# Conformer block tail and start-up: the last convolution chunk's PSUM banks, layer-norm hand-off, parameter copies and first weight split rearranged

A Trainium2 kernel in raw Bass, reviewed for correctness before it was run.

## The reference

~~~python
import math
import jax, jax.numpy as jnp
from jax import lax
import numpy as np
D_MODEL = 2048
BATCH = 1
SEQ = 256
DEPTH = 2
N_MIXERS = 2
RMS_EPS = 1e-6
LN_EPS = 1e-5
CONV_WIDTH = 31
DA_HEADS = 8
DA_HEAD_DIM = D_MODEL // (2 * DA_HEADS)
DA_V_DIM = 2 * DA_HEAD_DIM
ROPE_THETA = 500000.0
ROT_DIM = DA_HEAD_DIM // 4
Q_BLOCK = 128
D_FF = 5504
FFN_CONV_WIDTH = 3
N_CONF = (DEPTH + 1) // 2
N_ATTN = DEPTH // 2
kernel_name = "hybrid_conformer_diffattn_convffn"
def rms_norm(x, g):
    xf = x.astype(jnp.float32)
    y = xf * lax.rsqrt(jnp.mean(xf * xf, axis=-1, keepdims=True) + RMS_EPS)
    return y.astype(x.dtype) * g
def layer_norm(x, g, b):
    xf = x.astype(jnp.float32)
    mu = jnp.mean(xf, axis=-1, keepdims=True)
    var = jnp.mean(jnp.square(xf - mu), axis=-1, keepdims=True)
    y = (xf - mu) * lax.rsqrt(var + LN_EPS)
    return y.astype(x.dtype) * g + b
def causal_dwconv(x, w, b):
    k = w.shape[0]
    c = x.shape[-1]
    y = lax.conv_general_dilated(
        x, w[:, None, :].astype(x.dtype), window_strides=(1,),
        padding=[(k - 1, 0)], dimension_numbers=("NWC", "WIO", "NWC"),
        feature_group_count=c)
    return y + b
def partial_rope(x, positions):
    half = ROT_DIM // 2
    inv_freq = ROPE_THETA ** (-jnp.arange(half, dtype=jnp.float32) / half)
    ang = positions.astype(jnp.float32)[..., None] * inv_freq
    cos = jnp.cos(ang)[:, :, None, :]
    sin = jnp.sin(ang)[:, :, None, :]
    xr = x[..., :ROT_DIM].astype(jnp.float32)
    x1, x2 = xr[..., :half], xr[..., half:]
    rot = jnp.concatenate([x1 * cos - x2 * sin, x2 * cos + x1 * sin], axis=-1)
    return jnp.concatenate([rot.astype(x.dtype), x[..., ROT_DIM:]], axis=-1)
def conformer_conv(x, w_in, b_in, dw, dw_b, ln_g, ln_b, w_out, b_out):
    h = x @ w_in + b_in
    a, gate = jnp.split(h, 2, axis=-1)
    h = a * jax.nn.sigmoid(gate)
    h = causal_dwconv(h, dw, dw_b)
    h = jax.nn.silu(layer_norm(h, ln_g, ln_b))
    return h @ w_out + b_out
def diff_attention(x, positions, w_qkv, lq1, lk1, lq2, lk2, subln_g, w_o, layer_idx):
    b, s, _ = x.shape
    qkv = x @ w_qkv
    q, k, v = jnp.split(qkv, [2 * DA_HEADS * DA_HEAD_DIM, 4 * DA_HEADS * DA_HEAD_DIM], axis=-1)
    q = q.reshape(b, s, 2 * DA_HEADS, DA_HEAD_DIM)
    k = k.reshape(b, s, 2 * DA_HEADS, DA_HEAD_DIM)
    v = v.reshape(b, s, DA_HEADS, DA_V_DIM)
    q = partial_rope(q, positions) * (DA_HEAD_DIM ** -0.5)
    k = partial_rope(k, positions)
    lam_init = 0.8 - 0.6 * math.exp(-0.3 * layer_idx)
    lam = (jnp.exp(jnp.sum(lq1.astype(jnp.float32) * lk1.astype(jnp.float32)))
           - jnp.exp(jnp.sum(lq2.astype(jnp.float32) * lk2.astype(jnp.float32)))
           + lam_init)
    n_blk = s // Q_BLOCK
    q_blocks = q.reshape(b, n_blk, Q_BLOCK, 2 * DA_HEADS, DA_HEAD_DIM).transpose(1, 0, 2, 3, 4)
    key_idx = jnp.arange(s)
    neg = jnp.finfo(jnp.float32).min
    def one_block(args):
        qi, blk = args
        sc = jnp.einsum("bqhd,bkhd->bhqk", qi, k).astype(jnp.float32)
        q_idx = blk * Q_BLOCK + jnp.arange(Q_BLOCK)
        mask = key_idx[None, :] <= q_idx[:, None]
        sc = jnp.where(mask, sc, neg)
        p = jax.nn.softmax(sc, axis=-1).reshape(b, DA_HEADS, 2, Q_BLOCK, s)
        a = p[:, :, 0] - lam * p[:, :, 1]
        return jnp.einsum("bhqk,bkhe->bqhe", a.astype(v.dtype), v)
    o = lax.map(one_block, (q_blocks, jnp.arange(n_blk)))
    o = o.transpose(1, 0, 2, 3, 4).reshape(b, s, DA_HEADS, DA_V_DIM)
    o = rms_norm(o, subln_g) * (1.0 - lam_init)
    return o.reshape(b, s, DA_HEADS * DA_V_DIM) @ w_o
def conv_ffn(x, w_gate, w_up, dw, dw_b, w_down):
    g = causal_dwconv(x @ w_gate, dw, dw_b)
    return (jax.nn.silu(g) * (x @ w_up)) @ w_down
def setup_inputs(seed: int = 0) -> dict:
    key = jax.random.key(seed)
    ks = jax.random.split(key, 32)
    f32 = jnp.float32
    D, F = D_MODEL, D_FF
    def nrm(k, shape, scale):
        return jax.random.normal(k, shape, f32) * scale
    x = jax.random.normal(ks[0], (BATCH, SEQ, D), f32)
    positions = jnp.broadcast_to(jnp.arange(SEQ, dtype=jnp.int32)[None, :], (BATCH, SEQ))
    return {
        "x": x,
        "positions": positions,
        "norm_mix": 1.0 + nrm(ks[1], (DEPTH, D), 0.01),
        "norm_ffn": 1.0 + nrm(ks[2], (DEPTH, D), 0.01),
        "norm_final": 1.0 + nrm(ks[3], (D,), 0.01),
        "conv_w_in": nrm(ks[4], (N_CONF, D, 2 * D), D ** -0.5),
        "conv_b_in": nrm(ks[5], (N_CONF, 2 * D), 0.01),
        "conv_dw": nrm(ks[6], (N_CONF, CONV_WIDTH, D), CONV_WIDTH ** -0.5),
        "conv_dw_b": nrm(ks[7], (N_CONF, D), 0.01),
        "conv_ln_g": 1.0 + nrm(ks[8], (N_CONF, D), 0.01),
        "conv_ln_b": nrm(ks[9], (N_CONF, D), 0.01),
        "conv_w_out": nrm(ks[10], (N_CONF, D, D), D ** -0.5),
        "conv_b_out": nrm(ks[11], (N_CONF, D), 0.01),
        "attn_w_qkv": nrm(ks[12], (N_ATTN, D, 2 * DA_HEADS * DA_HEAD_DIM * 2 + DA_HEADS * DA_V_DIM), D ** -0.5),
        "attn_lq1": nrm(ks[13], (N_ATTN, DA_HEAD_DIM), 0.1),
        "attn_lk1": nrm(ks[14], (N_ATTN, DA_HEAD_DIM), 0.1),
        "attn_lq2": nrm(ks[15], (N_ATTN, DA_HEAD_DIM), 0.1),
        "attn_lk2": nrm(ks[16], (N_ATTN, DA_HEAD_DIM), 0.1),
        "attn_subln_g": 1.0 + nrm(ks[17], (N_ATTN, DA_V_DIM), 0.01),
        "attn_w_o": nrm(ks[18], (N_ATTN, DA_HEADS * DA_V_DIM, D), (DA_HEADS * DA_V_DIM) ** -0.5),
        "ffn_w_gate": nrm(ks[19], (DEPTH, D, F), D ** -0.5),
        "ffn_w_up": nrm(ks[20], (DEPTH, D, F), D ** -0.5),
        "ffn_dw": nrm(ks[21], (DEPTH, FFN_CONV_WIDTH, F), FFN_CONV_WIDTH ** -0.5),
        "ffn_dw_b": nrm(ks[22], (DEPTH, F), 0.01),
        "ffn_w_down": nrm(ks[23], (DEPTH, F, D), F ** -0.5),
    }
def reference(x, positions, norm_mix, norm_ffn, norm_final,
              conv_w_in, conv_b_in, conv_dw, conv_dw_b, conv_ln_g, conv_ln_b,
              conv_w_out, conv_b_out,
              attn_w_qkv, attn_lq1, attn_lk1, attn_lq2, attn_lk2, attn_subln_g, attn_w_o,
              ffn_w_gate, ffn_w_up, ffn_dw, ffn_dw_b, ffn_w_down):
    for i in range(DEPTH):
        h = rms_norm(x, norm_mix[i])
        j = i // N_MIXERS
        if i % N_MIXERS == 0:
            mix = conformer_conv(h, conv_w_in[j], conv_b_in[j], conv_dw[j], conv_dw_b[j],
                                 conv_ln_g[j], conv_ln_b[j], conv_w_out[j], conv_b_out[j])
        else:
            mix = diff_attention(h, positions, attn_w_qkv[j], attn_lq1[j], attn_lk1[j],
                                 attn_lq2[j], attn_lk2[j], attn_subln_g[j], attn_w_o[j], i)
        x = x + mix
        h = rms_norm(x, norm_ffn[i])
        x = x + conv_ffn(h, ffn_w_gate[i], ffn_w_up[i], ffn_dw[i], ffn_dw_b[i], ffn_w_down[i])
    return rms_norm(x, norm_final)
_drawn_inputs = setup_inputs
def setup_inputs(seed=0):
    import zlib
    import numpy as np
    out = dict(_drawn_inputs(seed))
    spreads = {}
    factors = {'norm_mix': 5.653,
     'norm_ffn': 6.009,
     'norm_final': 34.613,
     'conv_b_in': 5.719,
     'conv_ln_g': 5.95,
     'conv_ln_b': 5.543,
     'conv_b_out': 9.286,
     'attn_lq1': 64.0,
     'attn_lk1': 51.52,
     'attn_subln_g': 64.0,
     'ffn_dw_b': 8.0,
     'conv_dw_b': 6.0,
     'attn_lq2': 5.556,
     'attn_lk2': 6.058}
    for name, (base, spread) in spreads.items():
        noise = np.random.default_rng([zlib.crc32(name.encode()), seed]).standard_normal(out[name].shape)
        drawn = base * np.exp(spread * noise) if base else spread * noise
        out[name] = __import__('jax').numpy.asarray(drawn.astype(out[name].dtype))
    for name, factor in factors.items():
        out[name] = (out[name] * factor).astype(out[name].dtype)
    return out
~~~

## The kernel before

This version passed the check below.

Parts that the change does not touch are left out, as marked.

~~~python
from contextlib import ExitStack
import numpy as np
import concourse.bass as bass
from concourse import mybir
P = 128
F32 = mybir.dt.float32
F32R = mybir.dt.float32r
I32 = mybir.dt.int32
ALU = mybir.AluOpType
ACT = mybir.ActivationFunctionType
AX = mybir.AxisListType
HEADS = 8
ROPE_THETA = 500000.0
RMS_EPS = 1e-6
LN_EPS = 1e-5
LAMBDA_INIT = 0.8 - 0.6 * float(np.exp(-0.3))
X_PARTS = 4
STAGES = 4
PIECES = 4
BANKS = 4
BLOCK_TILES = 16
PI_INT = int("3243F6A8885A308D313198A2E03707344A4093822299F31D0082EFA98EC4E6C89", 16)
def two_pi_pieces(scale_log2, count=5, bits=13):
    top = PI_INT.bit_length()
    rest, out = PI_INT, []
# ... lines 26 to 75 left out
def trunk(nc, x_in, positions, norm_mix, norm_ffn, norm_final, conv_w_in, conv_b_in, conv_dw, conv_dw_b,
          conv_ln_g, conv_ln_b, conv_w_out, conv_b_out, attn_w_qkv, attn_lq1, attn_lk1, attn_lq2, attn_lk2,
          attn_subln_g, attn_w_o, ffn_w_gate, ffn_w_up, ffn_dw, ffn_dw_b, ffn_w_down, rope_rows, dft_rows, out):
    _, T, D = x_in.shape
    F = ffn_w_gate.shape[2]
    STACK = conv_dw.shape[0]
    TAPS = STACK // 3 - 1
    FTAPS = ffn_dw.shape[1]
    KD, KF, TB = D // P, F // P, T // P
    FPAD = FTAPS - 1
    HALF = (3 * (P + TAPS - 1) // 2 - 1) // 2
    ROWS = HALF + 1
    SCALE = float(P) ** -0.5
    ROT = 32
    assert T == 256 and TB == 2 and KD == 16 and D == HEADS * 2 * P and F % P == 0 and KF % 2 == 1
    WIDE = 4 * P
    KB = BLOCK_TILES // 4
    CH = D // WIDE
    ND = (KF + KB - 1) // KB
    NB = {"conv_in": KD // KB, "conv_out": KD // KB, "down0": ND, "v": KD // KB, "wo": KD // KB, "down1": ND}
    B, C = {}, {}
# ... lines 97 to 102 left out
    BLOCKS = blocks
    ORDER = {name: [(c, j) for c in range(2 * CH if name == "conv_in" else CH) for j in range(NB[name])] for name in NB}
# ... lines 105 to 108 left out
    ENDS = {name: {ORDER[name].index((c, NB[name] - 1)): c for c in range(CH)} for name in NB}
    SHORT = {B[name] + ND * c + ND - 1 for name in ("down0", "down1") for c in range(CH)}
# ... lines 111 to 114 left out
    CONSTS = 6
    TAP_TURNS = {6: (0, 1), 7: (2, 3, 4), 8: (5, 6, 7)}
# ... lines 117 to 119 left out
    GATE = {"up0": 0, "up1": KF}
    BATCH = 1
# ... lines 122 to 126 left out
    STAT = {name: n for n, name in enumerate(["input", "conv_out", "down0", "wo", "down1"])}
    with ExitStack() as ctx:
        def sb(name, shape, dt=F32, stack=ctx):
            return stack.enter_context(nc.sbuf_tensor("sb_" + name, shape, dt))
        def sem(name):
            return ctx.enter_context(nc.semaphore(name))
# ... lines 133 to 225 left out
        acc = ctx.enter_context(nc.psum_tensor("acc", [P, BANKS, 2 * T], F32))
        aux = ctx.enter_context(nc.psum_tensor("aux", [P, 4, 2 * T], F32))
# ... lines 228 to 280 left out
        def _(sp):
# ... lines 282 to 391 left out
            for b, scaled_rows, cols in pieces:
                sp.wait_ge(scaled_rows, 1)
                sp.dma_start(out_v[b][:, cols], resid[:, b, cols]).then_inc(stored, 16)
            sp.wait_ge(stored, 16 * len(pieces))
        @block.gpsimd
        def _(pool):
# ... lines 398 to 410 left out
            MAGIC = 1.5 * 2.0 ** 23
            PIECE_COUNT, SCALES = 5, (18, 9, 0)
# ... lines 413 to 435 left out
        def _(act):
            act.dma_start(rows_d[:, :], norm_mix.rearrange("l (c p) -> (l c) p", p=P)).then_inc(par_d_loaded, 16)
            act.dma_start(stage[:, 0, WIDE:2 * WIDE], conv_w_in[0][P:2 * P, D:D + WIDE]).then_inc(tile_landed[1], 16)
            def warm_up(func, at=0):
                nc.scalar.activation(warm[:, at:at + 1], const[:, 0:1], func)
            def hi(i, n, h):
                per, first = n
                size, off = columns(first)[h], h * columns(first)[0]
# ... lines 444 to 449 left out
                nc.scalar.activation(w_hi[:, (2 * first + h) % PIECES, 0:size],
                                     stage[:, first % STAGES, off:off + size], ACT.Copy).then_inc(hi_ready, 1)
            def hi_tile(q):
                act.wait_ge(tile_landed[q], 16)
                nc.scalar.activation(w_hi[:, 0, WIDE * q:WIDE * (q + 1)], stage[:, 0, WIDE * q:WIDE * (q + 1)],
                                     ACT.Copy).then_inc(hi_ready if q else first_hi, 1)
            def copy_corr(i, base_block, block_n, chunk_n, corr_n):
                act.wait_ge(pieces_done, 2 * 4 * i + 2 * (base_block + block_n) + 2)
                nc.scalar.activation(corr[:, chunk_n % BANKS, :], acc[:, chunk_n % BANKS, T:2 * T],
                                     ACT.Copy).then_inc(corr_ready, 1)
            def operand(i, dst, src, scale, oper):
                nc.scalar.activation(dst, src, ACT.Copy, scale=scale).then_inc(operand_hi, 1)
            def squares(n, c, unit0):
                for b in range(TB):
# ... lines 464 to 471 left out
            def x_hi(q, part=range(4)):
                for k in [4 * q + f for f in part]:
                    act.wait_ge(x_turned, k + 1)
                    operand(0, normed[:, k, 0:T], aux[:, k % BANKS, 0:T], par_d[:, k:k + 1], 0)
            def x_squares(q):
                for b in range(TB):
# ... lines 478 to 485 left out
            def glu_hi(c):
                for b in range(TB):
                    act.wait_ge(glu_ready, TB * c + b + 1)
                    if c:
                        act.wait_ge(forward_done, 4 * (c - 1) + 2 * b + 2)
                    nc.scalar.activation(glu_op[:, b, 0, :], value_t[b], ACT.Copy).then_inc(glu_high, 1)
            def prod_hi(c, b):
                if c:
                    if b == 0:
                        act.wait_ge(source_done, c)
                    else:
                        act.wait_ge(inverse_done, TB * c)
                for m in range(2):
                    act.wait_ge(prod_ready, 4 * c + 2 * b + m + 1)
                    if b == 0 and m == 0:
                        act.wait_ge(dw_bias_loaded, 16 * TB * (c + 1))
                    nc.scalar.activation(prod_op[0:ROWS, b, m, 0, :], prod[0:ROWS, 2 * b + m, :], ACT.Copy).then_inc(prod_high, 1)
            def keep_conv(c, b, banks):
                act.wait_ge(inverse_done, TB * c + b + 1)
                if (c, b) == (CH - 1, TB - 1):
                    act.wait_ge(conv_measured, TB * CH)
                nc.scalar.activation(conv[:, b, WIDE * c:WIDE * (c + 1)], banks[:, b, :], ACT.Copy).then_inc(conv_kept, 1)
            def taps_hi():
                act.wait_ge(taps_loaded, 16)
                act.wait_ge(dft_loaded, 16)
                nc.scalar.activation(kern_op[:, :, :], dft_in[0:STACK, 6:8, :], ACT.Copy).then_inc(taps_high, 1)
                nc.scalar.activation(taps_op[:, :], rows_t[:, :], ACT.Copy).then_inc(taps_high, 1)
            def keep_taps(n):
                act.wait_ge(taps_turned, n + 1)
                nc.scalar.activation(tap_rows[0:HALF, n % 2, WIDE * (n // 2):WIDE * (n // 2 + 1)],
                                     aux[0:HALF, n % BANKS, :], ACT.Copy).then_inc(taps_kept, 1)
            act.wait_ge(par_kept, 1)
            act.wait_ge(const_ready, 3)
            warm_up(ACT.Square)
            for q in range(2):
                x_hi(0, [q])
                hi_tile(q)
            x_hi(0, [2, 3])
            hi(0, (0, 0), 1)
            x_hi(1)
            hi(0, (0, 1), 0)
            hi(0, (0, 1), 1)
            for at in range(len(ORDER["conv_in"]) - 1):
                c, j = divmod(at, 8)
                hi(0, (0, at + 2), 0)
                if at in (2, 3):
                    x_squares(2 * (at - 2))
                    x_squares(2 * (at - 2) + 1)
# ... lines 534 to 540 left out
                if 0 < c < CH - 1 and j == 6:
                    for b in range(TB):
                        keep_conv(c - 1, b, aux)
                if at == 7:
                    act.wait_ge(dft_loaded, 16)
                    nc.scalar.activation(dft_hi[:, :, :], dft_in[:, 0:6, :], ACT.Copy).then_inc(dft_high, 1)
                if c > 0 and j == 0:
                    glu_hi(c - 1)
                if c > 0 and j in (3, 4):
                    prod_hi(c - 1, j - 3)
                hi(0, (0, at + 2), 1)
                if at < 2:
                    x_hi(at + 2)
# ... lines 554 to 558 left out
                    nc.scalar.activation(cos_t[:, :], cos_t[:, :], ACT.Sin, bias=const[0:ROT, 2:3],
                                         scale=-1.0).then_inc(angle_acted, 1)
                    nc.scalar.activation(sin_t[:, :], sin_t[:, :], ACT.Sin, scale=rope_c[:, 1:2]).then_inc(angle_acted, 1)
            last = CH - 1
            glu_hi(last)
            keep_conv(last - 1, 0, acc)
            prod_hi(last, 0)
            keep_conv(last - 1, 1, acc)
            prod_hi(last, 1)
            keep_conv(last, 0, aux)
            hi(0, (0, B["conv_out"] + 1), 0)
            warm_up(ACT.Sqrt)
            for b in range(TB):
                act.wait_ge(ln_ready, b + 1)
                nc.scalar.activation(ln_root[:, b:b + 1], ln_mean[:, b, 1:2], ACT.Sqrt,
                                     bias=const[:, 1:2]).then_inc(ln_rooted, 1)
            keep_conv(last, 1, aux)
            warm_up(ACT.Silu, 1)
            def norm_quarter(q):
                for k in range(4 * q, 4 * q + 4):
                    act.wait_ge(ln_turned, k + 1)
                    if k >= BANKS:
                        act.wait_ge(operand_ready, OPER["norm"] + k - BANKS + 1)
                    nc.scalar.activation(corr[:, k % BANKS, :], aux[:, k % BANKS, 0:T], ACT.Silu,
                                         bias=par_c[:, KD + k:KD + k + 1], scale=par_c[:, k:k + 1]).then_inc(ln_silu, 1)
                    act.wait_ge(ln_silu, k + 1)
                    nc.scalar.activation(conv_op[:, k, 0:T], corr[:, k % BANKS, :], ACT.Copy).then_inc(operand_hi, 1)
            norm_quarter(0)
            hi(0, (0, B["conv_out"] + 1), 1)
            def norm_hi(n, c, gain):
                for f in range(4):
                    k = 4 * c + f
                    act.wait_ge(resid_turned, 4 * CH * (n - 1) + k + 1)
                    operand(0, normed[:, k, 0:T], aux[:, f, 0:T], par_d[:, gain * KD + k:gain * KD + k + 1], 0)
            def project(name, gain, ahead=2, norm=None):
                n, ends = STAT[name], ENDS[name]
                for at in range(CH * NB[name]):
                    m = B[name] + at
# ... lines 597 to 601 left out
                    if ahead <= at + 2 and m + 2 < BLOCKS:
                        hi(0, (0, m + 2), 0)
                    if before is not None and gain is not None:
                        norm_hi(n, before, gain)
                    if ahead <= at + 2 and m + 2 < BLOCKS:
                        hi(0, (0, m + 2), 1)
                    if at == CH * NB[name] - 2:
                        warm_up(ACT.Sqrt)
# ... lines 610 to 616 left out
            def up_turn(i, name, layer, first=None, pairs=2):
                for e in range(pairs):
                    n = B[name] + 2 * e
                    f = 2 * i + e
                    hi(i, (4, n + 2), 0)
                    copy_corr(i, B[name], 2 * e, C[name] + 2 * e, 0)
                    if e == 1:
                        hidden_high(i, name, 0)
                    elif first is None:
                        hidden_high(i - 1, name, 1)
                    hi(i, (4, n + 2), 1)
                    hi(i, (4, n + 3), 0)
                    act.wait_ge(gate_ready, GATE[name] + 2 * i + e + 1)
                    nc.scalar.activation(acted[:, e, :], scaled[:, e, :], ACT.Silu,
                                         bias=par_f[:, layer, bass.ds(FTAPS * KF + f, 1)]).then_inc(gate_acted, 1)
                    copy_corr(i, B[name], 2 * e + 1, C[name] + 2 * e + 1, 0)
                    hi(i, (4, n + 3), 1)
            def up(name, layer, before):
                up_turn(0, name, layer, before)
# ... lines 636 to 643 left out
            def exps(i):
                for e in range(2):
                    for b in range(TB):
                        if e == 0 and b == 0:
                            act.wait_ge(biased, i)
                        lo, up_ = (0, P) if b == 0 else (P, 3 * P)
                        nc.scalar.activation(expo[:, e, lo:up_], score[:, e, lo:up_], ACT.Exp,
                                             bias=biases[:, 2 * e + b:2 * e + b + 1], scale=SCALE,
                                             accum_out=sums[:, 2 * e + b:2 * e + b + 1]).then_inc(exped, 1)
            def keep_probs(i):
                act.wait_ge(prob_turned, i)
                nc.scalar.activation(probs_t[:, i - 1, :], aux[:, 2, 0:3 * P], ACT.Copy).then_inc(prob_kept, 1)
            def qk_turn(i, before):
                for j in range(4):
# ... lines 658 to 715 left out
            for b in range(TB):
# ... lines 717 to 723 left out
                if b == 0:
                    act.wait_ge(rms_ready, len(STAT))
                    act.wait_ge(gained, TB * (CH - 1))
                    rows = resid[:, 0, 0:D - WIDE]
                    nc.scalar.activation(rows, rows, ACT.Copy, scale=row_scale[:, n, 0:1]).then_inc(row_scaled[0], 1)
                else:
                    act.wait_ge(rms_ready, len(STAT) + 1)
                    rows = resid[:, 1, D - 2 * WIDE:D - WIDE]
                    nc.scalar.activation(rows, rows, ACT.Copy, scale=row_scale[:, n, 1:2]).then_inc(third_scaled, 1)
        @block.vector
        def _(dve):
            own = Steps(dve, dve_step)
            def lo(i, n, h):
                per, first = n
                size, off = columns(first)[h], h * columns(first)[0]
# ... lines 739 to 742 left out
            def chunk_sum(dst, i, chunk_n, corr_n):
# ... lines 744 to 746 left out
                dve.wait_ge(evacuated, 4 * i + chunk_n + 1 + BANKS)
            def low_part(dst, src, scale, count):
                dve.wait_ge(operand_hi, count)
                nc.vector.scalar_tensor_tensor(out=dst[:, T:2 * T], in0=src, scalar=scale,
                                               in1=dst[:, 0:T].bitcast(F32), op0=ALU.mult,
# ... lines 752 to 771 left out
            nc.vector.memset(const[:, 2:3], float(np.pi / 2)).then_inc(const_ready, 1)
            def keep(n, dst, src):
                dve.wait_ge(par_turned, n + 1)
                nc.vector.tensor_copy(dst, src).then_inc(par_kept, 1)
            dve.wait_ge(consts_ready, CONSTS)
            keep(0, par_d[:, 0:2 * KD], acc[:, 0, 0:2 * KD])
            dve.wait_ge(par_kept, 1)
            def lo_tile(q):
                if q:
                    dve.wait_ge(hi_ready, 1)
                else:
                    dve.wait_ge(first_hi, 1)
                cols = slice(WIDE * q, WIDE * (q + 1))
                nc.vector.tensor_tensor(w_lo[:, 0, cols], stage[:, 0, cols], w_hi[:, 0, cols].bitcast(F32),
                                        ALU.subtract).then_inc(lo_ready if q else first_lo, 1)
            def x_lo(q, part=range(4)):
                for k in [4 * q + f for f in part]:
                    low_part(normed[:, k, :], aux[:, k % BANKS, 0:T], par_d[:, k:k + 1], OPER["x"] + k + 1)
            def keep_gate(c):
                dve.wait_ge(in_rows_loaded, 16 * 2 * (c + 1))
                dve.wait_ge(pieces_done, 2 * (8 * c + 4))
                for b in range(TB):
                    nc.vector.scalar_tensor_tensor(out=gate_t[b], in0=acc[:, b, :], scalar=row_scale[:, 0, b:b + 1],
                                                   in1=in_rows[:, c % 2, 0, :], op0=ALU.mult,
                                                   op1=ALU.add).then_inc(evacuated, 1)
            def glu(c):
                for b in range(TB):
                    if c == CH - 1 and b == 0:
                        dve.wait_ge(rows_done, 1)
                    else:
                        dve.wait_ge(pieces_done, 2 * (8 * c + 8))
                    nc.vector.scalar_tensor_tensor(out=value_t[b], in0=acc[:, TB + b, :], scalar=row_scale[:, 0, b:b + 1],
                                                   in1=in_rows[:, c % 2, 1, :], op0=ALU.mult,
                                                   op1=ALU.add).then_inc(evacuated, 1)
# ... lines 806 to 821 left out
                    nc.vector.tensor_tensor(prod[0:HALF, 2 * b + m, :], aux[0:HALF, 2 * b + m, :],
                                            tap_rows[0:HALF, m, WIDE * c:WIDE * (c + 1)],
                                            ALU.mult).then_inc(prod_ready, 1)
            def prod_lo(c, b):
                for m in range(2):
                    dve.wait_ge(prod_high, 4 * c + 2 * b + m + 1)
                    nc.vector.tensor_tensor(prod_op[0:ROWS, b, m, 1, :], prod[0:ROWS, 2 * b + m, :],
                                            prod_op[0:ROWS, b, m, 0, :].bitcast(F32),
                                            ALU.subtract).then_inc(prod_split, 1)
            def measure_conv(c, b):
                if (c, b) == (CH - 1, TB - 1):
                    dve.wait_ge(inverse_done, TB * CH)
                    src = aux[:, b, :]
                else:
                    dve.wait_ge(conv_kept, TB * c + b + 1)
                    src = conv[:, b, WIDE * c:WIDE * (c + 1)]
                nc.vector.bn_stats(ln_sum[:, b, c, :], src).then_inc(conv_measured, 1)
            def taps_lo():
                dve.wait_ge(taps_high, 2)
                nc.vector.tensor_tensor(kern_op[64:STACK, :, :], dft_in[64:STACK, 6:8, :],
                                        kern_op[64:STACK, :, :].bitcast(F32), ALU.subtract).then_inc(taps_ready, 1)
                nc.vector.tensor_tensor(taps_op[32:64, :], rows_t[32:64, :], taps_op[32:64, :].bitcast(F32),
                                        ALU.subtract).then_inc(taps_ready, 1)
            def norm_split(k):
                dve.wait_ge(operand_hi, OPER["norm"] + k + 1)
                nc.vector.tensor_tensor(conv_op[:, k, T:2 * T], corr[:, k % BANKS, :],
                                        conv_op[:, k, 0:T].bitcast(F32), ALU.subtract).then_inc(operand_ready, 1)
            own.turn(0, 1 + 3)
            for q in range(2):
                x_lo(0, [q])
                lo_tile(q)
            x_lo(0, [2, 3])
            lo(0, (0, 0), 1)
            x_lo(1)
            lo(0, (0, 1), 0)
            lo(0, (0, 1), 1)
            for at in range(len(ORDER["conv_in"]) - 1):
                c, j = divmod(at, 8)
                lo(0, (0, at + 2), 0)
                if at == X_PARTS:
                    row_squares(STAT["input"])
                    taps_lo()
                    row_scales(STAT["input"], True)
                if j == 4:
                    keep_gate(c)
                if c > 0 and j == 0:
                    glu(c - 1)
                if c > 0 and j in (3, 4):
                    multiply(c - 1, j - 3)
                    prod_lo(c - 1, j - 3)
                if 0 < c < CH - 1 and j == 6:
                    for b in range(TB):
                        measure_conv(c - 1, b)
                if at != 9:
                    lo(0, (0, at + 2), 1)
                if at < 2:
                    x_lo(at + 2)
                if at == 5:
                    nc.vector.memset(prod[:, :, :], 0.0).then_inc(prod_cleared, 1)
                if at == 7:
                    dve.wait_ge(dft_high, 1)
                    nc.vector.tensor_tensor(dft_lo[:, :, :], dft_in[:, 0:6, :], dft_hi[:, :, :].bitcast(F32),
                                            ALU.subtract).then_inc(dft_ready, 1)
                if at == 9:
                    keep(1, par_c[:, :], aux[:, 1, 0:2 * KD + 2])
                    nc.vector.tensor_copy(par_d[:, 2 * KD:4 * KD], aux[:, 1, 2 * T - 2 * KD:2 * T])
                    dve.wait_ge(par_turned, 3)
                    for k in range(FTAPS + 1):
                        ins = nc.vector.tensor_copy(par_f[:, :, k * KF:(k + 1) * KF],
                                                    aux[:, 0, k * 2 * KF:(k + 1) * 2 * KF
                                                        ].rearrange("p (l f) -> p l f", l=2))
                    ins.then_inc(par_kept, 1)
                    dve.wait_ge(par_kept, 3)
                    own.mark(nc.vector.tensor_scalar(subln[:, :], par_c[:, 2 * KD:2 * KD + 2], 1.0 - LAMBDA_INIT, None,
                                                     ALU.mult))
                    lo(0, (0, at + 2), 1)
                if at == 6:
                    dve.wait_ge(lam_loaded, 64)
                    own.mark(nc.vector.tensor_tensor(lam_prod[:, :, :], lam_rows[:, 0:2, :], lam_rows[:, 2:4, :], ALU.mult))
                    own.wait()
                    nc.vector.tensor_reduce(lam_sum[:, 0:2], lam_prod[:, :, :], AX.X, ALU.add).then_inc(lam_summed, 1)
                if at == 7:
                    dve.wait_ge(lam_exped, 1)
                    own.mark(nc.vector.tensor_tensor(lam_neg[:, :], lam_exp[:, 1:2], lam_exp[:, 0:1], ALU.subtract))
                    own.wait()
                    own.mark(nc.vector.tensor_scalar(lam_neg[:, :], lam_neg[:, :], LAMBDA_INIT, None, ALU.subtract))
                if at == 14:
                    dve.wait_ge(angle_ready, 1)
# ... lines 910 to 917 left out
            for b in range(TB):
                measure_conv(last, b)
                dve.wait_ge(conv_measured, TB * last + b + 1)
                nc.vector.bn_aggr(ln_mean[:, b, :], ln_sum[:, b, :, :]).then_inc(ln_ready, 1)
            own.done()
            own.turn(0, TB)
            for b in range(TB):
                dve.wait_ge(ln_rooted, b + 1)
                own.mark(nc.vector.reciprocal(ln_root[:, b:b + 1], ln_root[:, b:b + 1]))
            for q in range(CH):
                for b in range(TB):
                    if q == 0:
                        own.wait(b + 1)
                    elif q == CH - 1:
                        dve.wait_ge(conv_kept, TB * last + b + 1)
                    cols = conv[:, b, WIDE * q:WIDE * (q + 1)]
                    nc.vector.tensor_scalar(cols, cols, ln_mean[:, b, 0:1], ln_root[:, b:b + 1], ALU.subtract,
                                            ALU.mult).then_inc(ln_scaled, 1)
                if q == 1:
                    for k in range(2):
                        norm_split(k)
                    lo(0, (0, B["conv_out"] + 1), 0)
                if q == 2:
                    for k in range(2, 4):
                        norm_split(k)
                    lo(0, (0, B["conv_out"] + 1), 1)
            own.done()
            def norm_quarter(q):
# ... lines 946 to 954 left out
            def evict(name, c, at):
                dve.wait_ge(pieces_done, 2 * (B[name] + at + 1))
                for b in range(TB):
                    cols = resid[:, b, WIDE * c:WIDE * (c + 1)]
                    unit = C[name] + TB * c + b
                    nc.vector.tensor_tensor(cols, acc[:, unit % BANKS, :], cols, ALU.add).then_inc(evacuated, 1)
            def norm_low(name, c, gain):
                for f in range(4):
                    k = 4 * c + f
                    low_part(normed[:, k, :], aux[:, f, 0:T], par_d[:, gain * KD + k:gain * KD + k + 1],
                             OPER[name] + k + 1)
            def regain(c):
                dve.wait_ge(gain_loaded, 16)
                dve.wait_ge(squared, TB * (CH * STAT["down1"] + c + 1))
                for b in range(TB):
                    cols = resid[:, b, WIDE * c:WIDE * (c + 1)]
                    nc.vector.tensor_tensor(cols, cols, gain_rows[:, WIDE * c:WIDE * (c + 1)],
                                            ALU.mult).then_inc(gained, 1)
            def project(name, gain, bias=False, ahead=2, norm=None):
# ... lines 974 to 976 left out
                for at in range(CH * NB[name]):
# ... lines 978 to 981 left out
                    if ahead <= at + 2 and m + 2 < BLOCKS:
                        lo(0, (0, m + 2), 0)
                    if before is not None and gain is not None:
                        norm_low(name, before, gain)
                    if at in ends and (gain is not None or ends[at] < CH - 1):
                        evict(name, ends[at], at)
                    if ahead <= at + 2 and m + 2 < BLOCKS:
                        lo(0, (0, m + 2), 1)
                    if gain is None and at - 2 in ends:
                        regain(ends[at - 2])
# ... lines 992 to 1119 left out
            MAXIMA, COMBINE = 2 + 4, 2 + 2
# ... lines 1121 to 1193 left out
            def last_rows(b):
# ... lines 1195 to 1199 left out
                unit = C["down1"] + TB * (CH - 1) + b
                nc.vector.tensor_tensor(cols, acc[:, unit % BANKS, :], cols, ALU.add).then_inc(evacuated, 1)
            def last_scale(b):
                dve.wait_ge(squared, TB * (CH * n + CH - 1) + b + 1)
# ... lines 1204 to 1223 left out
        def _(pe):
            def block_mm(i, blocks_per_turn, block_n, chunk_n, operand, arrivals=(), halfway=None):
# ... lines 1226 to 1228 left out
                for h in range(2):
# ... lines 1230 to 1233 left out
                    for q in range(0, KD // 2, 2):
                        for p in (q, q + 1):
                            for tile, count in arrivals:
                                if tile == k + p:
                                    pe.wait_ge(operand_ready, count)
                            high_product(bank, slot, p, operand, k + p, k + p == 0)
                        for p in (q, q + 1):
# ... lines 1241 to 1249 left out
            def wide_block(name, at, operand, tiles, arrivals=(), halfway=None, between=None):
# ... lines 1251 to 1255 left out
                for h in range(2):
# ... lines 1257 to 1261 left out
                    for q in range(columns(n)[h] // WIDE):
# ... lines 1263 to 1267 left out
                        for tile, count in arrivals:
                            if tile == k:
                                pe.wait_ge(operand_ready, count)
                        wide = slice(WIDE * q, WIDE * (q + 1))
                        for b in range(TB):
# ... lines 1273 to 1321 left out
            def stat(n):
# ... lines 1323 to 1326 left out
                ins.then_inc(stat_ready, 1)
            def turn_rows(bank, at, src, rows):
                return nc.tensor.transpose(aux[:, bank, at:at + rows], src, ident[0:rows, 0:rows])
            def keep_clock(out, count):
                for _ in range(count):
                    nc.tensor.matmul(out, ones[:, :], ident[:, :], start=True, stop=True)
            pe.wait_ge(consts_ready, 3)
            keep_clock(acc[:, 3, 0:P], 5)
            def turn_x(q, part=range(4)):
                pe.wait_ge(x_first if q == 0 and 0 in part else x_loaded[q], 16)
# ... lines 1337 to 1352 left out
            def turn_params():
                pe.wait_ge(taps_kept, 2 * CH)
                pe.wait_ge(par_c_loaded, 16 * 4)
                turn_rows(1, 2 * T - 2 * KD, rows_n[:, :], 2 * KD)
                turn_rows(1, 0, rows_c[:, :], 2 * KD + 2).then_inc(par_turned, 1)
                pe.wait_ge(par_f_loaded, 16 * 4)
                for k in range(FTAPS + 1):
                    ins = turn_rows(0, k * 2 * KF, rows_f[:, k, :], 2 * KF)
                ins.then_inc(par_turned, 1)
            def triple(out, stationary, moving, begin, end):
                (s_hi, s_lo), (m_hi, m_lo) = stationary, moving
                nc.tensor.matmul(out, s_hi, m_hi, start=begin, stop=False)
                nc.tensor.matmul(out, s_hi, m_lo, start=False, stop=False)
                return nc.tensor.matmul(out, s_lo, m_hi, start=False, stop=end)
            def forward(c, rows=range(TB)):
                if c == 0:
                    pe.wait_ge(dft_ready, 1)
                    pe.wait_ge(par_kept, 3)
                elif c < CH - 1:
                    pe.wait_ge(conv_kept, TB * c)
                for b in rows:
                    pe.wait_ge(glu_split, TB * c + b + 1)
                    for m in range(2):
                        triple(aux[0:HALF, 2 * b + m, :], (dft_hi[:, m, 0:HALF], dft_lo[:, m, 0:HALF]),
                               (glu_op[:, b, 0, :], glu_op[:, b, 1, :]), True, True).then_inc(forward_done, 1)
            def inverse(c, banks):
                for b in range(TB):
                    for source in range(b + 1):
                        for m in range(2):
                            at = 2 + 2 * (b - source) + m
                            pe.wait_ge(prod_split, 4 * c + 2 * source + m + 1)
                            ins = triple(banks[:, b, :], (dft_hi[0:ROWS, at, :], dft_lo[0:ROWS, at, :]),
                                         (prod_op[0:ROWS, source, m, 0, :], prod_op[0:ROWS, source, m, 1, :]),
                                         source == 0 and m == 0, source == b and m == 1)
                        if b and source == 0:
                            ins.then_inc(source_done, 1)
                    ins.then_inc(inverse_done, 1)
            pe.wait_ge(par_d_loaded, 16)
            nc.tensor.transpose(acc[:, 0, 0:2 * KD], rows_d[:, :], ident[0:2 * KD, 0:2 * KD]).then_inc(par_turned, 1)
            turn_x(0, [0, 1])
            keep_clock(acc[:, 3, 0:P], 6)
            pe.wait_ge(par_kept, 1)
            def start_x(at, k):
                if at == 0 and k == 1:
# ... lines 1397 to 1399 left out
            for at in range(len(ORDER["conv_in"])):
# ... lines 1401 to 1408 left out
                elif 0 < c < CH - 1 and j == 5:
                    halfway = lambda: inverse(c - 1, aux)
                if at == len(ORDER["conv_in"]) - 1:
                    rows_first("conv_in", at, [at], normed, KD)
                    break
                wide_block("conv_in", at, normed, KD, [(k, OPER["x"] + k + 1) for k in range(KD)] if at < 4 else (),
                           halfway, start_x)
            pe.wait_ge(evacuated, BANKS + C["conv_out"] - TB)
            forward(CH - 1, [0])
            inverse(CH - 2, acc)
            forward(CH - 1, [1])
            inverse(CH - 1, aux)
            keep_clock(aux[:, 3, 0:P], 9)
            def turn_norm(q):
                pe.wait_ge(ln_scaled, TB * (q + 1))
                for k in range(4 * q, 4 * q + 4):
                    if q:
                        pe.wait_ge(ln_silu, k + 1 - BANKS)
                    for b in range(TB):
                        ins = nc.tensor.transpose(aux[:, k % BANKS, b * P:(b + 1) * P], conv[:, b, k * P:(k + 1) * P],
                                                  ident[:, :])
                    ins.then_inc(ln_turned, 1)
            def next_norm(at, k):
                if at % 2 == 1 and at < 2 * CH - 1 and k == 1:
                    turn_norm(at // 2 + 1)
            pe.wait_ge(conv_kept, TB * CH)
            turn_norm(0)
            project("conv_out", conv_op, KD, [(k, OPER["norm"] + k + 1) for k in range(KD)], next_norm)
            def up(name, before):
                arrivals = [(0, OPER[name] - 4)] + [(KD - 4 + f, OPER[name] - 3 + f) for f in range(4)]
                block_mm(0, 4, B[name], C[name], normed, arrivals, lambda: turn_resid(before, CH - 1))
                block_mm(0, 4, B[name] + 1, C[name] + 1, normed, halfway=lambda: stat(STAT[before]))
                for j in range(2, 4):
                    block_mm(0, 4, B[name] + j, C[name] + j, normed)
                with pe.Fori(1, KF // 2) as i:
# ... lines 1444 to 1478 left out
            def v_block(i, j):
# ... lines 1480 to 1482 left out
                for h in range(2):
                    pe.wait_ge(lo_ready, 2 * first + h + 1)
                    slot = (2 * first + h) % PIECES
                    for q in range(2):
                        k = 4 * j + 2 * h + q
                        wide = slice(4 * P * q, 4 * P * (q + 1))
                        for b in range(TB):
                            bank = (C["v"] + 2 * i + b) % BANKS
                            high, low = normed[:, k, b * P:(b + 1) * P], normed[:, k, T + b * P:T + (b + 1) * P]
                            nc.tensor.matmul(acc[:, bank, :], high, w_hi[:, slot, wide], start=k == 0, stop=False)
                            nc.tensor.matmul(acc[:, bank, :], high, w_lo[:, slot, wide], start=False, stop=False)
                            ins = nc.tensor.matmul(acc[:, bank, :], low, w_hi[:, slot, wide], start=False,
                                                   stop=k == KD - 1)
                    ins.then_inc(pieces_done, 1)
# ... lines 1497 to 1542 left out
_OUT = (1, 256, 2048)
_NAMES = ["x", "positions", "norm_mix", "norm_ffn", "norm_final", "conv_w_in", "conv_b_in", "conv_dw", "conv_dw_b",
          "conv_ln_g", "conv_ln_b", "conv_w_out", "conv_b_out", "attn_w_qkv", "attn_lq1", "attn_lk1", "attn_lq2",
          "attn_lk2", "attn_subln_g", "attn_w_o", "ffn_w_gate", "ffn_w_up", "ffn_dw", "ffn_dw_b", "ffn_w_down"]
def kernel(**inputs):
# ... lines 1548 to 1553 left out
    arrays["in_rope_rows"] = np.stack([np.tile(frequency, 2), np.repeat([-1.0, 1.0], half)], 1).astype(np.float32)
# ... lines 1555 to 1559 left out
    args = [nc.dram_tensor(k, a.shape, mybir.dt.from_np(a.dtype), kind="ExternalInput").ap()
            for k, a in arrays.items()]
    out = nc.dram_tensor("out_dram", _OUT, F32, kind="ExternalOutput").ap()
# ... lines 1563 to 1566 left out
~~~

## The change

The change shortens the stretch between the convolution and its output projection. The last chunk's inverse transform goes into `acc` banks 2 and 3, so `aux` is free for the layer-norm transposes at once, and the second row block's copy to SBUF moves behind the first quarter of SiLU. The first normalised quarter is scaled and transposed in two halves so the PE can start earlier. At the start, the second half of the first weight block is split before x tiles 2 and 3, and the parameter copies on VectorE move one block earlier.

~~~diff
--- before.py
+++ after.py
@@ -499,13 +499,13 @@
                     act.wait_ge(prod_ready, 4 * c + 2 * b + m + 1)
                     if b == 0 and m == 0:
                         act.wait_ge(dw_bias_loaded, 16 * TB * (c + 1))
                     nc.scalar.activation(prod_op[0:ROWS, b, m, 0, :], prod[0:ROWS, 2 * b + m, :], ACT.Copy).then_inc(prod_high, 1)
-            def keep_conv(c, b, banks):
+            def keep_conv(c, b, banks, at_bank=0):
                 act.wait_ge(inverse_done, TB * c + b + 1)
                 if (c, b) == (CH - 1, TB - 1):
                     act.wait_ge(conv_measured, TB * CH)
-                nc.scalar.activation(conv[:, b, WIDE * c:WIDE * (c + 1)], banks[:, b, :], ACT.Copy).then_inc(conv_kept, 1)
+                nc.scalar.activation(conv[:, b, WIDE * c:WIDE * (c + 1)], banks[:, at_bank + b, :], ACT.Copy).then_inc(conv_kept, 1)
             def taps_hi():
                 act.wait_ge(taps_loaded, 16)
                 act.wait_ge(dft_loaded, 16)
                 nc.scalar.activation(kern_op[:, :, :], dft_in[0:STACK, 6:8, :], ACT.Copy).then_inc(taps_high, 1)
@@ -519,10 +519,10 @@
             warm_up(ACT.Square)
             for q in range(2):
                 x_hi(0, [q])
                 hi_tile(q)
+            hi(0, (0, 0), 1)
             x_hi(0, [2, 3])
-            hi(0, (0, 0), 1)
             x_hi(1)
             hi(0, (0, 1), 0)
             hi(0, (0, 1), 1)
             for at in range(len(ORDER["conv_in"]) - 1):
@@ -564,16 +564,15 @@
             keep_conv(last - 1, 0, acc)
             prod_hi(last, 0)
             keep_conv(last - 1, 1, acc)
             prod_hi(last, 1)
-            keep_conv(last, 0, aux)
+            keep_conv(last, 0, acc, TB)
             hi(0, (0, B["conv_out"] + 1), 0)
             warm_up(ACT.Sqrt)
             for b in range(TB):
                 act.wait_ge(ln_ready, b + 1)
                 nc.scalar.activation(ln_root[:, b:b + 1], ln_mean[:, b, 1:2], ACT.Sqrt,
                                      bias=const[:, 1:2]).then_inc(ln_rooted, 1)
-            keep_conv(last, 1, aux)
             warm_up(ACT.Silu, 1)
             def norm_quarter(q):
                 for k in range(4 * q, 4 * q + 4):
                     act.wait_ge(ln_turned, k + 1)
@@ -583,8 +582,9 @@
                                          bias=par_c[:, KD + k:KD + k + 1], scale=par_c[:, k:k + 1]).then_inc(ln_silu, 1)
                     act.wait_ge(ln_silu, k + 1)
                     nc.scalar.activation(conv_op[:, k, 0:T], corr[:, k % BANKS, :], ACT.Copy).then_inc(operand_hi, 1)
             norm_quarter(0)
+            keep_conv(last, 1, acc, TB)
             hi(0, (0, B["conv_out"] + 1), 1)
             def norm_hi(n, c, gain):
                 for f in range(4):
                     k = 4 * c + f
@@ -827,12 +827,24 @@
                     dve.wait_ge(prod_high, 4 * c + 2 * b + m + 1)
                     nc.vector.tensor_tensor(prod_op[0:ROWS, b, m, 1, :], prod[0:ROWS, 2 * b + m, :],
                                             prod_op[0:ROWS, b, m, 0, :].bitcast(F32),
                                             ALU.subtract).then_inc(prod_split, 1)
+            def keep_params():
+                keep(1, par_c[:, :], aux[:, 1, 0:2 * KD + 2])
+                nc.vector.tensor_copy(par_d[:, 2 * KD:4 * KD], aux[:, 1, 2 * T - 2 * KD:2 * T])
+                dve.wait_ge(par_turned, 3)
+                for k in range(FTAPS + 1):
+                    ins = nc.vector.tensor_copy(par_f[:, :, k * KF:(k + 1) * KF],
+                                                aux[:, 0, k * 2 * KF:(k + 1) * 2 * KF
+                                                    ].rearrange("p (l f) -> p l f", l=2))
+                ins.then_inc(par_kept, 1)
+                dve.wait_ge(par_kept, 3)
+                own.mark(nc.vector.tensor_scalar(subln[:, :], par_c[:, 2 * KD:2 * KD + 2], 1.0 - LAMBDA_INIT, None,
+                                                 ALU.mult))
             def measure_conv(c, b):
                 if (c, b) == (CH - 1, TB - 1):
                     dve.wait_ge(inverse_done, TB * CH)
-                    src = aux[:, b, :]
+                    src = acc[:, TB + b, :]
                 else:
                     dve.wait_ge(conv_kept, TB * c + b + 1)
                     src = conv[:, b, WIDE * c:WIDE * (c + 1)]
                 nc.vector.bn_stats(ln_sum[:, b, c, :], src).then_inc(conv_measured, 1)
@@ -849,10 +861,10 @@
             own.turn(0, 1 + 3)
             for q in range(2):
                 x_lo(0, [q])
                 lo_tile(q)
+            lo(0, (0, 0), 1)
             x_lo(0, [2, 3])
-            lo(0, (0, 0), 1)
             x_lo(1)
             lo(0, (0, 1), 0)
             lo(0, (0, 1), 1)
             for at in range(len(ORDER["conv_in"]) - 1):
@@ -871,31 +883,19 @@
                     prod_lo(c - 1, j - 3)
                 if 0 < c < CH - 1 and j == 6:
                     for b in range(TB):
                         measure_conv(c - 1, b)
-                if at != 9:
-                    lo(0, (0, at + 2), 1)
+                if at == 8:
+                    keep_params()
+                lo(0, (0, at + 2), 1)
                 if at < 2:
                     x_lo(at + 2)
                 if at == 5:
                     nc.vector.memset(prod[:, :, :], 0.0).then_inc(prod_cleared, 1)
                 if at == 7:
                     dve.wait_ge(dft_high, 1)
                     nc.vector.tensor_tensor(dft_lo[:, :, :], dft_in[:, 0:6, :], dft_hi[:, :, :].bitcast(F32),
                                             ALU.subtract).then_inc(dft_ready, 1)
-                if at == 9:
-                    keep(1, par_c[:, :], aux[:, 1, 0:2 * KD + 2])
-                    nc.vector.tensor_copy(par_d[:, 2 * KD:4 * KD], aux[:, 1, 2 * T - 2 * KD:2 * T])
-                    dve.wait_ge(par_turned, 3)
-                    for k in range(FTAPS + 1):
-                        ins = nc.vector.tensor_copy(par_f[:, :, k * KF:(k + 1) * KF],
-                                                    aux[:, 0, k * 2 * KF:(k + 1) * 2 * KF
-                                                        ].rearrange("p (l f) -> p l f", l=2))
-                    ins.then_inc(par_kept, 1)
-                    dve.wait_ge(par_kept, 3)
-                    own.mark(nc.vector.tensor_scalar(subln[:, :], par_c[:, 2 * KD:2 * KD + 2], 1.0 - LAMBDA_INIT, None,
-                                                     ALU.mult))
-                    lo(0, (0, at + 2), 1)
                 if at == 6:
                     dve.wait_ge(lam_loaded, 64)
                     own.mark(nc.vector.tensor_tensor(lam_prod[:, :, :], lam_rows[:, 0:2, :], lam_rows[:, 2:4, :], ALU.mult))
                     own.wait()
@@ -923,15 +923,15 @@
             own.turn(0, TB)
             for b in range(TB):
                 dve.wait_ge(ln_rooted, b + 1)
                 own.mark(nc.vector.reciprocal(ln_root[:, b:b + 1], ln_root[:, b:b + 1]))
-            for q in range(CH):
+            for q, first, count in ((0, 0, 2), (0, 2, 2), *((q, 4 * q, 4) for q in range(1, CH))):
                 for b in range(TB):
-                    if q == 0:
+                    if first == 0:
                         own.wait(b + 1)
                     elif q == CH - 1:
                         dve.wait_ge(conv_kept, TB * last + b + 1)
-                    cols = conv[:, b, WIDE * q:WIDE * (q + 1)]
+                    cols = conv[:, b, P * first:P * (first + count)]
                     nc.vector.tensor_scalar(cols, cols, ln_mean[:, b, 0:1], ln_root[:, b:b + 1], ALU.subtract,
                                             ALU.mult).then_inc(ln_scaled, 1)
                 if q == 1:
                     for k in range(2):
@@ -1374,15 +1374,15 @@
                     pe.wait_ge(glu_split, TB * c + b + 1)
                     for m in range(2):
                         triple(aux[0:HALF, 2 * b + m, :], (dft_hi[:, m, 0:HALF], dft_lo[:, m, 0:HALF]),
                                (glu_op[:, b, 0, :], glu_op[:, b, 1, :]), True, True).then_inc(forward_done, 1)
-            def inverse(c, banks):
+            def inverse(c, banks, at_bank=0):
                 for b in range(TB):
                     for source in range(b + 1):
                         for m in range(2):
                             at = 2 + 2 * (b - source) + m
                             pe.wait_ge(prod_split, 4 * c + 2 * source + m + 1)
-                            ins = triple(banks[:, b, :], (dft_hi[0:ROWS, at, :], dft_lo[0:ROWS, at, :]),
+                            ins = triple(banks[:, at_bank + b, :], (dft_hi[0:ROWS, at, :], dft_lo[0:ROWS, at, :]),
                                          (prod_op[0:ROWS, source, m, 0, :], prod_op[0:ROWS, source, m, 1, :]),
                                          source == 0 and m == 0, source == b and m == 1)
                         if b and source == 0:
                             ins.then_inc(source_done, 1)
@@ -1416,23 +1416,28 @@
             pe.wait_ge(evacuated, BANKS + C["conv_out"] - TB)
             forward(CH - 1, [0])
             inverse(CH - 2, acc)
             forward(CH - 1, [1])
-            inverse(CH - 1, aux)
+            inverse(CH - 1, acc, TB)
             keep_clock(aux[:, 3, 0:P], 9)
             def turn_norm(q):
-                pe.wait_ge(ln_scaled, TB * (q + 1))
+                if q:
+                    pe.wait_ge(ln_scaled, 2 * TB + TB * q)
                 for k in range(4 * q, 4 * q + 4):
+                    if k in (0, 2):
+                        pe.wait_ge(ln_scaled, TB * (k // 2 + 1))
                     if q:
                         pe.wait_ge(ln_silu, k + 1 - BANKS)
                     for b in range(TB):
                         ins = nc.tensor.transpose(aux[:, k % BANKS, b * P:(b + 1) * P], conv[:, b, k * P:(k + 1) * P],
                                                   ident[:, :])
                     ins.then_inc(ln_turned, 1)
             def next_norm(at, k):
+                if at == 1 and k == 0:
+                    pe.wait_ge(conv_kept, TB * CH)
                 if at % 2 == 1 and at < 2 * CH - 1 and k == 1:
                     turn_norm(at // 2 + 1)
-            pe.wait_ge(conv_kept, TB * CH)
+            pe.wait_ge(conv_kept, TB * CH - 1)
             turn_norm(0)
             project("conv_out", conv_op, KD, [(k, OPER["norm"] + k + 1) for k in range(KD)], next_norm)
             def up(name, before):
                 arrivals = [(0, OPER[name] - 4)] + [(KD - 4 + f, OPER[name] - 3 + f) for f in range(4)]
~~~

## The check

The check is the build for the chip, then a run in the instruction-level simulator with its race detector on. The run must end, and the outputs must be finite and agree with the reference within bounds. The ways it can end:

A. it passes
B. a data race: two accesses to the same memory (SBUF, PSUM or DRAM) that nothing orders, a PSUM bank conflict among them
C. a semaphore race: a wait that different increments can meet, or an increment or clear that is not ordered with a wait and can change what the wait sees
D. deadlock or hang: instructions wait on each other for ever, whether the build finds the cycle, the simulator stops, or the run times out
E. NaN or inf turns up in an output or on the way
F. wrong values: finite, but they differ from the reference by more than the check allows
G. a read of memory that was never written or still holds another tile's data, or an access out of bounds
H. the build refuses the kernel: no space, an operand or instruction that the hardware rules do not allow, or a check of the builder such as low-precision accumulation
I. the chip stops the program with an error

## The review, before the run

**Banks of the last inverse.** `inverse(CH - 1, acc, TB)` writes acc banks 2 and 3.
- The last readers of those banks are the two `glu(last)` reads of `acc[:, TB + b, :]`.
- `pe.wait_ge(evacuated, BANKS + C["conv_out"] - TB)` does not cover these two units.
- `forward(CH - 1, [0])` and `[1]` wait for `glu_split` 7 and 8, which VectorE raises after those reads. The banks are free, and PE order covers PE's own earlier writes.

**Readers of banks 2 and 3.**
- ScalarE copies bank 2 after `inverse_done` 7, while PE writes bank 3.
- VectorE's `bn_stats` reads bank 3 after `inverse_done` 8.
- `keep_conv(last, 1, acc, TB)` waits for `conv_measured` 8, so ScalarE and VectorE never share bank 3.
- All three source slices agree on `TB + b`.

**Next writer of acc.** PE now waits only for `conv_kept` 7 before `turn_norm(0)` and the projection.
- Chunk 0 uses banks 0 and 1. Their readers, `keep_conv(last - 1, ...)`, are counts 5 and 6, so they are covered.
- Banks 2 and 3 belong to chunk 1. `next_norm` turns quarters at odd `at`, which fits an order that alternates chunks 0 and 1, so chunk 1 would start at `at == 1`.
- The new `if at == 1 and k == 0: pe.wait_ge(conv_kept, TB * CH)` sits there. It is safe if `wide_block` calls `between` before tile k's matmuls. That call is left out. The gap before the arrival loop has room for it, and the k == 1 use is consistent with a block-local index. This place deserves the least trust: a call after the matmuls would be a race on bank 3.

**aux.** `keep_clock(aux[:, 3, 0:P], 9)` and `turn_norm(0)` overwrite the forward spectra. `inverse` has waited for every `prod_split` of the last chunk, which follows the `multiply` reads. Later quarters still wait for `ln_silu`.

**ln_scaled.** Five passes of two give 10.
- PE waits 2 before tile 0, 4 before tile 2, then 2·TB + TB·q = 6, 8, 10.
- The column ranges are 0–2, 2–4, 4–8, 8–12 and 12–16 tiles, with no gap or overlap.
- `own.wait(b + 1)` on the first pass covers the second, since both use the same reciprocal.
- The last pass waits for `conv_kept` 7 and 8.

**Cycle check in the tail.**
- ScalarE's `norm_quarter(0)` needs `ln_turned` 4, hence `ln_scaled` 4, which VectorE raises without waiting for `conv_kept` 8.
- ScalarE then runs `keep_conv(last, 1)`, whose two waits are already met, and the second `hi` half.
- VectorE's `lo(..., 1)` after q == 2 and its `conv_kept` 8 wait both follow from that. PE's wait at block 1 needs nothing later. There is no cycle.

**keep_params at 8.** VectorE now stops before piece 21, the second half of block 10.
- PE needs pieces 18 and 19 for block 9, and both were made at `at` = 7.
- `TAP_TURNS` ends at 8, and `turn_params` waits for `taps_kept` 8, so its natural place is block 9, before piece 21 is needed.
- ScalarE needs only `glu(0)`, which precedes `keep_params`.
- The parameter DMAs would be trapped only if they were queued behind block 14's stage load, which is unlikely for data used at block 9.
- `par_kept` still reaches 3. The four `own` marks keep their order, with `subln` after the lambda marks.

**Start-up order.** Both engines move the same half. `hi_ready` and `lo_ready` still go 1 (tile 1) then 2 (half 1). The move adds no wait on x tiles 2 and 3, and the `operand_hi` order is unchanged.

**Numerics and shapes.** The arithmetic is the same. Each inverse output covers all 128 partitions and a full 512-column bank, starting with `start=True`. The zero region is the whole bank, and no two groups share one.

Chances: A 0.84, B 0.06, C 0.01, D 0.06, E 0.005, F 0.01, G 0.005, H 0.01, I 0.00.

Forecast: A

## The result

The version passed the check. It also gave the right result on a Trainium2 chip.

## An earlier try

An earlier version of this change failed with a data race:

~~~text
PsumBankConflict: PSUM bank conflict (core 0): PE WRITE(acc) and the earlier Activation READ(acc) both use PSUM bank 3, partitions 0-31, and nothing orders them: the earlier instruction is Activation instruction #162 and engine PE is only synchronized with Activation instructions through #161. Two engines may not access one 2048-byte PSUM bank within the same 32-partition quadrant at the same time, reads included and whether or not their bytes overlap (here partitions 0-127 on Activation and 0-127 on PE): the bank is one single-ported RAM per partition and the hardware does not arbitrate. On trn2 the NEFF runs to completion and NRT reports TRAINIUM_NC_ERROR_TYPE_PSUM_COLLISION (NRT_EXEC_COMPLETED_WITH_ERR, code 1004), a colliding read can return corrupted data and a colliding Activation or DVE write is mostly dropped; measured for every pairing of a PE write, an Activation read or write and a DVE read or write in one block, clean across quadrants and across banks. Order the two with a semaphore wait, or put them on different banks. (neuron-cc's scheduler fences such pairs, in a pass concourse does not run; Tile serializes the accesses to each PSUM bank.)
[cut]
~~~

From that version to this one:

~~~diff
--- before.py
+++ after.py
@@ -1416,30 +1416,30 @@
             pe.wait_ge(evacuated, BANKS + C["conv_out"] - TB)
             forward(CH - 1, [0])
             inverse(CH - 2, acc)
             forward(CH - 1, [1])
             inverse(CH - 1, acc, TB)
             keep_clock(aux[:, 3, 0:P], 9)
             def turn_norm(q):
                 if q:
                     pe.wait_ge(ln_scaled, 2 * TB + TB * q)
-                if q == 1:
-                    pe.wait_ge(conv_kept, TB * CH)
                 for k in range(4 * q, 4 * q + 4):
                     if k in (0, 2):
                         pe.wait_ge(ln_scaled, TB * (k // 2 + 1))
                     if q:
                         pe.wait_ge(ln_silu, k + 1 - BANKS)
                     for b in range(TB):
                         ins = nc.tensor.transpose(aux[:, k % BANKS, b * P:(b + 1) * P], conv[:, b, k * P:(k + 1) * P],
                                                   ident[:, :])
                     ins.then_inc(ln_turned, 1)
             def next_norm(at, k):
+                if at == 1 and k == 0:
+                    pe.wait_ge(conv_kept, TB * CH)
                 if at % 2 == 1 and at < 2 * CH - 1 and k == 1:
                     turn_norm(at // 2 + 1)
             pe.wait_ge(conv_kept, TB * CH - 1)
             turn_norm(0)
             project("conv_out", conv_op, KD, [(k, OPER["norm"] + k + 1) for k in range(KD)], next_norm)
             def up(name, before):
                 arrivals = [(0, OPER[name] - 4)] + [(KD - 4 + f, OPER[name] - 3 + f) for f in range(4)]
                 block_mm(0, 4, B[name], C[name], normed, arrivals, lambda: turn_resid(before, CH - 1))
                 block_mm(0, 4, B[name] + 1, C[name] + 1, normed, halfway=lambda: stat(STAT[before]))
~~~

## Which parts matter

Each of these was run through the same check:

- the change without its part at lines 853 to 897 (from `x_lo(0, [2, 3])`) of the kernel before: passed the check
- the change without its part at lines 1384 to 1434 (from `ins = triple(banks[:, b, :], (dft_hi[0:ROWS, at, :], dft_lo[0:ROWS, at`) of the kernel before: deadlocked ("DeadlockException: Deadlock detected! / simulate(): machine quiescent with 25 timeline(s) still parked — deadlock: /   core 0 I-1027: parked on SemWait { wait: SyncWait { sync_type: semaphore, id: 172, ant_name: Some("ln_turned"), wait_mode: sem_ge_imm, wait_value: Some(1), wait_reg: None }, receive_overhead_ns: 8 }")

## Why

**Bank 3 and the next projection.** The last chunk's second row block now lands in acc bank 3, and ScalarE copies it out late, with `keep_conv(last, 1, acc, TB)` after `norm_quarter(0)`. PE starts the projection after only `pe.wait_ge(conv_kept, TB * CH - 1)`, which is 7 of 8. Count 8 is that late copy.

What protects bank 3 is the new line in `next_norm`: `if at == 1 and k == 0:` followed by `pe.wait_ge(conv_kept, TB * CH)`.

The earlier try decides this. There the same wait sat in `turn_norm` under `if q == 1:`. That call comes from `next_norm` at `at == 1` and `k == 1`, one tile later. The race detector reported a PE write of acc bank 3 against a ScalarE read of the same bank, with PE synchronised one ScalarE instruction short. The printed diff to the passing version only moves that wait from k == 1 to k == 0. So the first unordered write of bank 3 came before the k == 1 call and is covered by the k == 0 call. This also shows that the k == 0 call comes before the matmuls it must guard.

VectorE's read of bank 3 is covered by the same count. `keep_conv` waits for `conv_measured` at TB * CH before it copies.

**Why PE may not wait for 8 earlier.**
- ScalarE's order is `norm_quarter(0)`, which waits for `ln_turned` at 1, then `keep_conv(last, 1, acc, TB)`, which raises `conv_kept` to 8.
- PE's order in the old code is `pe.wait_ge(conv_kept, TB * CH)`, then `turn_norm(0)`, which raises `ln_turned`.
- With ScalarE's new order and PE's old one, PE waits for the copy and ScalarE waits for the turn.

The run without the part at lines 1384 to 1434 deadlocked with a wait parked on `ln_turned` at 1, as this predicts. The full wait therefore has a narrow window: after `turn_norm(0)` and before the first matmul into bank 3.

**Bank agreement.** `inverse(CH - 1, acc, TB)`, `src = acc[:, TB + b, :]` and `keep_conv(last, ..., acc, TB)` agree on acc bank `TB + b`: the inverse and the copies use banks 2 and 3, and the VectorE read runs for b == 1, so for bank 3. The earlier readers of those banks, the last `glu`, precede the last `glu_split`, which `forward(CH - 1, ...)` awaits. Leaving one of the three on `aux` would read stale data or race (not run alone; the run without lines 1384 to 1434 left the inverse on `aux` but deadlocked).

**`ln_scaled`.** The passes raise it to 2, 4, 6, 8 and 10. PE waits for 2 and 4 inside quarter 0 and for `2 * TB + TB * q`, which is 6, 8 and 10, afterwards. The old `TB * (q + 1)` would be 4 for quarter 1, fewer than the 6 at which its columns are scaled (not run alone).

**Start-up order and `keep_params`.** Without the part at lines 853 to 897 the check passed. VectorE's old order of the half-block split and its old place for the parameter copies therefore also work with the rest. The other parts do not depend on this one. The full version shows that waiting for the parameter transposes at `at == 8` closes no cycle.

**Not settled.** The body of `wide_block` is printed only in part, so the place of its call relative to the matmuls into bank 3 is inferred from the two outcomes. The race message is cut, and its printed part does not give the PE instruction's place. No run shows the time saved.

## On a chip

This version also gave the right result on a Trainium2 chip, which does not show what other timings would do. The Trainium skill's PSUM page says colliding readers can get wrong data near the edge of the overlap even without an error, so the ordering of bank 3 rests on the wait in the code and the race detector more than on a clean chip result.

## The review in hindsight

The forecast was right. The deciding step was to notice that `conv_kept` 7 covers the readers of banks 0 and 1 but not the late copy of bank 3, to find that bank 3 is next written in block 1, and to rest its safety on the wait at `at == 1 and k == 0`. The review called this the place that "deserves the least trust" and said a call after the matmuls "would be a race on bank 3". The earlier try, with the wait one tile later, failed with exactly that conflict.

The cycle check was also sound. It showed that VectorE reaches `ln_scaled` 4 without `conv_kept` 8 and that the late copy's two waits are already met. It did not add that the old full wait before `turn_norm(0)` would now deadlock, which the two engines' code order shows and the left-out run confirmed.

The weakest step was `keep_params`. That the parameter DMAs could be trapped behind a later load was dismissed as "unlikely"; the lines that would settle it are left out, and the pass closes it.

## What to carry to other kernels

When a PSUM read is moved later so that another engine can start sooner, check every other engine's access to that bank, reads included, and put the full wait before the first write that reuses it; one tile later was already a bank conflict here. Then check the other end: the wait must come after any work of the waiting engine that the reader's engine needs, directly or through a third engine, before it reaches the late read, or the engines deadlock. A weakened wait and a moved copy belong together, so trace both engines in code order as a pair.
